# A change to a kernel

A Trainium2 kernel in raw Bass. Each change is traced through the code before it is run; then its result is given, and at the end why.

## The inputs

From the reference program:

~~~python
D_MODEL = 1024
BATCH = 1
SEQ = 256
DEPTH = 1
DEC_BATCH = 1
DEC_SEQ = 64
PAST_LEN = 128
CHUNK = 64
QBLOCK = 128
GLA_HEADS = 4
GLA_DK = D_MODEL // 8
GLA_DV = D_MODEL // 4
GLA_LOW_RANK = 16
GLA_TAU = 16.0
SB_HEADS = 16
SB_DH = D_MODEL // SB_HEADS
N_GROUPS = 4
EXPERTS_PER_GROUP = 8
N_EXPERTS = N_GROUPS * EXPERTS_PER_GROUP
TOP_K_IN_GROUP = 2
EXPERT_FF = D_MODEL // 2
DEEPNORM_ALPHA = (2.0 * DEPTH) ** 0.25
DEEPNORM_BETA = (8.0 * DEPTH) ** -0.25
LN_EPS = 1e-5
GLA_QK = GLA_HEADS * GLA_DK
GLA_V = GLA_HEADS * GLA_DV
SB_W = SB_HEADS * SB_DH
IN_SPLITS = (GLA_QK, GLA_QK, GLA_V, GLA_V, GLA_LOW_RANK, SB_W, SB_W, SB_W, D_MODEL, D_MODEL)
IN_WIDTH = sum(IN_SPLITS)
IN_OFFSETS = tuple(int(o) for o in np.cumsum(IN_SPLITS)[:-1])
kernel_name = "streaming_gla_stickbreak_hmoe"
~~~

The reference program's inputs, by name, type and shape:

~~~text
x_prompt: float32 [1, 256, 1024]
x_sample: float32 [1, 64, 1024]
cache_sb_k: float32 [1, 1, 128, 16, 64]
cache_sb_v: float32 [1, 1, 128, 16, 64]
state_gla: float32 [1, 1, 4, 128, 256]
c_prompt: float32 [1, 1024]
c_sample: float32 [1, 1024]
w_cond: float32 [1, 1024, 6144]
b_cond: float32 [1, 6144]
w_in: float32 [1, 1024, 8208]
w_gla_a2: float32 [1, 16, 512]
b_gla_a: float32 [1, 512]
gla_norm_g: float32 [1, 4, 256]
w_branch_a: float32 [1, 1024, 1024]
w_branch_b: float32 [1, 1024, 1024]
w_out: float32 [1, 1024, 1024]
ln1_g: float32 [1, 1024]
ln1_b: float32 [1, 1024]
w_group: float32 [1, 1024, 4]
b_group: float32 [1, 4]
w_router: float32 [1, 1024, 32]
b_router: float32 [1, 32]
w_exp_gate: float32 [1, 32, 1024, 512]
w_exp_up: float32 [1, 32, 1024, 512]
w_exp_down: float32 [1, 32, 512, 1024]
ln2_g: float32 [1, 1024]
ln2_b: float32 [1, 1024]
~~~

## The kernel

This version passes the check below. Parts that the changes do not touch are left out, as marked.

~~~python
from contextlib import ExitStack
import concourse.bass as bass
from concourse import mybir
F32 = mybir.dt.float32
F32R = mybir.dt.float32r
BF16 = mybir.dt.bfloat16
I32 = mybir.dt.int32
ALU = mybir.AluOpType
ACT = mybir.ActivationFunctionType
AXX = mybir.AxisListType.X
P = 128
D = 1024
KT = D // P
SEQ, DSEQ, PAST = 256, 64, 128
T = SEQ + DSEQ
TR = (128, 128, 64)
TC = (slice(0, 128), slice(128, 256), slice(256, 320))
GH, DK, DV = 4, 128, 256
# ... lines 19 to 21 left out
E = NG * EPG
# ... lines 23 to 28 left out
FAR = 1e4
SKIP = 100000
SLOTS = 64
OVER = (2 * T) // SLOTS
ROUNDS = -(-T // SLOTS) - 1
CB = 512
CW = KT * CB
DENSE_RING = 2
HI_SLOT, COND_SLOT = 2, 3
RING = 9
LAST_ORDER = (0, 2, 1)
LEVELS = 8
SLOT_TURNS = (0, 11, 22, 32, 43, 54)
OUT_SLOTS = (7, 8)
EXTRA_SLOT = RING
NORM_BANKS = ((3, 4), (5, 6), (3, 4))
# ... lines 45 to 47 left out
def projection_groups():
    groups, chunks, turns = [], [], []
    def chunk(matrix, col, slot=None):
# ... lines 51 to 53 left out
    def cond(c, slot=None):
# ... lines 55 to 61 left out
    def project(name, i, matrix, first, engine="act"):
# ... lines 63 to 73 left out
    for name, first, n in (("qa", 0, 4), ("ka", 512, 4), ("va", 1024, 8)):
# ... lines 75 to 77 left out
    for name, first in (("qb", 3088), ("kb", 4112), ("vb", 5136)):
# ... lines 79 to 82 left out
    for name, first in (("ga", 2048), ("gta", 6160), ("gtb", 7184)):
# ... lines 84 to 97 left out
GROUPS, DENSE = projection_groups()
ND = len(DENSE)
PROJ_BANKS = 3
PROJECTIONS = [n for n, g in enumerate(GROUPS) if g[0] not in EXTRA + ("lra", "out")]
def group_index(name, i):
    return [g[:2] for g in GROUPS].index((name, i))
def taken_count(upto, engine):
    return sum(g[2] == engine for g in GROUPS[:upto + 1])
def build(nc, a, out):
    ctx = ExitStack()
    with ctx:
        def sb(name, shape, dt=F32, stack=ctx):
            return stack.enter_context(nc.sbuf_tensor(name, shape, dt))
        def sem(name):
            return ctx.enter_context(nc.semaphore(name))
        ident = sb("ident", [P, P])
        ones = sb("ones", [P, P])
# ... lines 115 to 118 left out
        ident_b = sb("ident_b", [P, P], BF16)
        mask_sb = sb("mask_sb", [P, 512], BF16)
        slot_iota = sb("slot_iota", [P, 3 * SLOTS])
        e_iota = sb("e_iota", [P, 3, E])
# ... lines 123 to 129 stand in the diff
        silu_c = sb("silu_c", [P, KT, 32])
        mod = sb("mod", [P, 6 * KT, 2])
# ... lines 132 to 226 left out
        h2T = sb("h2T", [P, KT, T], F32, s3)
# ... lines 228 to 231 left out
        x1 = sb("x1", [P, 3, D])
# ... lines 233 to 235 left out
        ones_b = sb("ones_b", [P, P], BF16)
        tri_b = sb("tri_b", [P, P], BF16)
# ... lines 238 to 243 left out
        oh2 = sb("oh2", [P, 3, E])
        chosen = sb("chosen", [P, 3, E], BF16)
        pos = sb("pos", [P, 3, E])
        val = sb("val", [P, 3, E])
        rep = sb("rep", [P, 3, ROUNDS, E], BF16)
# ... lines 249 to 253 left out
        onehot = sb("onehot", [P, 3, 2 * SLOTS])
        pcol = sb("pcol", [P, 3])
        vcol = sb("vcol", [P, 3, 4])
# ... lines 257 to 261 left out
        xrow = [sb(f"xrow{i}", [P, CB]) for i in range(3)]
        xg = hf[:, 1, 0:CB].rearrange("p (q c s) -> p q c s", q=4, c=2)
        gs = hf[:, 0, 0:FF]
        xg_first = gf_rows[:, 0, 0:CB].rearrange("p (q c s) -> p q c s", q=4, c=2)
# ... lines 266 to 283 stand in the diff
            h_dve h_act h_pool hi_ready lo_ready lra_hi lra_lo h_moved ob_hi_ready ob_lo_ready cond_in
            proj_ready taken_act taken_dve xla_ps la_ready b_ps b_ready dec_ready exp_ready pd_ready lev_ps
            lev_taken lev_added kd_ready ke_ready ke_t ket_ready st_ps st_ready qe_ready go_ps go_ready ck_t
# ... lines 287 to 295 stand in the diff
        chunk_in = [sem(f"chunk_in{i}") for i in range(RING + 1)]
# ... lines 297 to 299 left out
            def add(self, ins):
                self.n += 1
                return ins.then_inc(self.s, 1)
            def done(self):
                self.eng.wait_ge(self.s, self.n)
# ... lines 305 to 307 left out
        def arrived(i):
            slot = DENSE[i][2]
# ... lines 310 to 312 left out
        def expert_use(s, turn):
            before = sum(c[2] == s for c in DENSE) if s != COND_SLOT else 0
# ... lines 315 to 323 left out
        def fin_bank(t, c):
            return bank[((0, 4), (2, 6), (7, 5))[t][c]][0:TR[t], :]
        block = ctx.enter_context(nc.Block())
        @block.sync
        def _(sp):
            def expert_chunk(e, q, slot):
                s = chunk_in[slot]
                dst = ring[slot]
# ... lines 332 to 342 left out
            def freed(i):
                before = [n for n in range(i) if DENSE[n][2] == DENSE[i][2]]
                if DENSE[i][2] == EXTRA_SLOT:
                    return freed(i - 1)
                if DENSE[i][2] in OUT_SLOTS:
                    return group_index("bb", KT - 1) + 1
# ... lines 349 to 355 stand in the diff
                    sp.wait_ge(*consumed(before[-1]))
# ... lines 357 to 368 stand in the diff
            sp.wait_ge(S["stored"], 32)
            expert_chunk(1, 0, 6)
            sp.wait_ge(*consumed(ND - 2))
            expert_chunk(0, 1, 1)
            expert_chunk(1, 1, 7)
            sp.wait_ge(*consumed(ND - 1))
# ... lines 375 to 410 left out
                sp.sem_inc(S["sp_passed"], 1)
# ... lines 412 to 425 left out
        def _(pool):
            ch = Chain(pool, S["pool_chain"])
            def select(t, pattern, base, cm, fill, op=ALU.is_ge):
                ch.done()
                ch.add(pool.affine_select(out=t, in_=t, compare_op=op, fill=fill, base=base, pattern=pattern,
                                          channel_multiplier=cm))
# ... lines 432 to 436 left out
            select(ident[:, :], [[-1, P]], 0, 1, 1.0, ALU.not_equal)
            ch.done()
# ... lines 439 to 445 stand in the diff
            select(neg_tri[:, :], [[-1, P]], 0, 1, 0.0)
            select(tri_strict[:, :], [[1, P]], -1, -1, 0.0)
            select(tri_tau[:, 0:P], [[1, P]], 0, -1, 0.0)
# ... lines 449 to 455 stand in the diff
                view = levels[:, n, :].rearrange("p (b c) -> p b c", c=size)
# ... lines 457 to 489 left out
            def rest(upto):
                while rests[0] < min(upto, len(PROJECTIONS)):
                    n = rests[0]
                    slot, c = DENSE[GROUPS[PROJECTIONS[n]][3]][2], slice((n % 4) * P, (n % 4 + 1) * P)
# ... lines 494 to 524 left out
            pool.dma_start(x1[:, 0:2, :], a["x_prompt"][0].rearrange("(t p) d -> p t d", p=P)).then_inc(S["x1_in"], 16)
            pool.dma_start(x1[0:64, 2, :], a["x_sample"][0]).then_inc(S["x1_in"], 16)
# ... lines 527 to 529 left out
            rest(PROJECTIONS.index(group_index("ba", 0)) + 4)
            pool.dma_start(b_route[:, 0:NG], a["b_group"][0].partition_broadcast(P)).then_inc(S["x1_in"], 16)
            pool.dma_start(b_route[:, NG:NG + E], a["b_router"][0].partition_broadcast(P)).then_inc(S["x1_in"], 16)
# ... lines 533 to 538 stand in the diff
                    pool.wait_ge(S["xg_t"], n - 2)
                if not isinstance(n, int):
# ... lines 541 to 576 left out
            pool.wait_ge(S["plan_ready"], 1)
# ... lines 578 to 582 left out
                pool.nop()
# ... lines 584 to 599 stand in the diff
                pool.wait_ge(S["normed_first"], c + 1)
                pool.tensor_tensor(x1[:, 0, h], x1[:, 0, h], ln2[:, 0, h], ALU.mult).then_inc(S["scaled_first"], 1)
                pool.wait_ge(S["scaled_first"], c + 1)
                pool.tensor_tensor(x1[:, 0, h], x1[:, 0, h], ln2[:, 1, h], ALU.add).then_inc(S["fin_ready0"], 1)
        @block.scalar
        def _(act):
# ... lines 606 to 616 left out
            def take(name, i):
# ... lines 618 to 638 left out
                elif name in ("vat", "vbt"):
                    dst = va if name == "vat" else vb
                    X.activation(dst[:, 0:2, i * P:i * P + P], src[:, 0:2 * P].rearrange("p (t d) -> p t d", t=2), ACT.Copy)
                    ins = X.activation(dst[0:64, 2, i * P:i * P + P], src[0:64, 2 * P:3 * P], ACT.Copy)
                else:
                    dst = {"ga": ga, "gta": gta, "gtb": gtb}[name]
# ... lines 645 to 664 left out
            def modulate(k):
                for g_, c in ((0, slice(0, SEQ)), (1, slice(SEQ, T))):
                    ch.add(X.activation(htmp[k][:, c], htmp[k][:, c], ACT.Identity, bias=mod[:, k, g_:g_ + 1],
                                        scale=mod[:, KT + k, g_:g_ + 1]))
# ... lines 669 to 776 left out
            first = PROJECTIONS.index(g[0])
# ... lines 778 to 800 left out
            for j in range(KT):
# ... lines 802 to 808 left out
                X.activation(m_hi[:, j, :], gta[:, j, :], ACT.Copy).then_inc(S["m_hi_ready"], 1)
            high_out(7)
# ... lines 811 to 817 stand in the diff
                last.then_inc(S["h2_act"], 1)
            def modulated_rows(n):
                t, c = divmod(n, 2)
                act.wait_ge(S["hb_t"], n + 1)
                dst = hf[0:TR[t], t, :].rearrange("r (b p q) -> r p b q", b=2, q=4)[:, 64 * c:64 * c + 64]
# ... lines 823 to 848 left out
            def silu(n, gs=gs):
# ... lines 850 to 864 stand in the diff
# ... lines 865 to 868 left out
            for e in range(3 + (E - 7) // 3 * 3, E - 1):
                silu(e)
                if e + 2 in slot_rows:
                    act.wait_ge(S["slots_ps"], e + 5 - E)
                    X.activation(slot_rows[e + 2], bank[7][:, 0:T], ACT.Copy).then_inc(S["slots_ready"], 1)
# ... lines 874 to 886 left out
            for i, t in enumerate(LAST_ORDER):
                act.wait_ge(S["nrm_sum"], 9 + i)
                deviation(t, 1)
                if i == 1:
                    act.wait_ge(S["shift_ready"], 1)
                    for c in range(2):
                        X.activation(x1[:, 0, c * CB:c * CB + CB], fin_bank(0, c), ACT.Identity, bias=shift[:, 0:1],
                                     scale=rstd[:, 0:1]).then_inc(S["normed_first"], 1)
            for t in (2, 0, 1):
                act.wait_ge(*((S["fin_ready"], LAST_ORDER.index(t)) if t else (S["fin_ready0"], 2)))
                dst = out["y_prompt"][0][t * P:t * P + P, :] if t < 2 else out["y_sample"][0]
# ... lines 898 to 900 left out
        def _(pe):
# ... lines 902 to 923 left out
            def idle_products(b, count):
                for _ in range(count):
                    mm(b[:, :], ident_b[:, :], mask_sb[:, :], start=True, stop=True)
# ... lines 927 to 1150 left out
            def turn_keys(n):
                t, c = divmod(n, 2)
                b = bank[5 + n % 3]
                if n >= 3:
                    pe.wait_ge(S["kb_tok"], n - 2)
                elif n == 0:
                    pe.wait_ge(S["w_ready"], SH)
# ... lines 1158 to 1170 stand in the diff
                feat(ob_hi, ob_lo, None if i else "ob_lo_ready")
# ... lines 1172 to 1179 stand in the diff
                    pe.wait_ge(S["oa_ready"], i - 1)
                else:
                    pe.wait_ge(S["o_taken"], KT)
                for t in range(3):
# ... lines 1184 to 1193 stand in the diff
                if n < 2:
# ... lines 1195 to 1229 left out
            pe.wait_ge(S["taken_dve"], taken_count(group_index("out", 5), "dve"))
# ... lines 1231 to 1234 left out
            turn_modulated(1)
# ... lines 1236 to 1242 stand in the diff
            for n in range(2, 6):
                turn_modulated(n)
            def first_rows():
                pe.wait_ge(S["hb_ready"], 6)
                pe.wait_ge(S["onehot_ready"], 1)
# ... lines 1248 to 1253 left out
            def index(n):
                pe.wait_ge(S["onehot_ready"], n + 1)
                pe.wait_ge(S["vcol_ready"], n + 1)
                if not isinstance(n, int) or n:
                    pe.wait_ge(S["sidx_ready"], n)
                if isinstance(n, int) and n in slot_rows:
                    if n == E - 1:
                        pe.wait_ge(S["slots_ready"], 1)
                    for t in range(3):
                        m = TR[t]
                        last = nc.tensor.transpose(bank[7][:, TC[t]], onehot[0:m, t, :], ident[0:m, 0:m])
                    last.then_inc(S["slots_ps"], 1)
                for t in range(3):
# ... lines 1267 to 1291 stand in the diff
                    pe.sem_inc(S["pe_passed"], 1)
                quarters = xrow[b][:, :].rearrange("r (p q) -> r q p", q=4)
# ... lines 1294 to 1296 left out
            def gate_up(n, s, turn, xg=xg, ks=range(KT)):
                pe.wait_ge(S["xg_ready"], n + 1)
                pe.wait_ge(chunk_in[s], turn(s))
                pe.wait_ge(chunk_in[s + 1], turn(s + 1))
                for k in ks:
                    for q in range(2):
                        last = mm(bank[1][64 * q:64 * q + 64, :], xg[:, k % 4, k // 4, :],
                                  ring[s + q][:, k * FF:k * FF + FF], start=(k == 0), stop=(k == KT - 1),
                                  skip_group_check=True)
# ... lines 1306 to 1338 left out
            pe.wait_ge(S["flag_ready"], 1)
            mm(bank[4][:, 0:1], tri_strict[:, :], flags[:, 0:1], start=True, stop=True).then_inc(S["xr_ps"], 1)
            gate_up(0, 0, use_0, xg_first, range(KT // 2, KT))
            pe.wait_ge(S["pick_ready"], 1)
# ... lines 1343 to 1355 stand in the diff
            down(0, 0, use_0)
# ... lines 1357 to 1366 left out
            def add_rows(e, t, start, stop):
                pe.wait_ge(S["ys_ready"], e + 1)
                pe.wait_ge(S["slots_ready"], e + 3 - E)
                for c in range(2):
                    half = slice(64 * c, 64 * c + 64)
                    last = mm(fin_bank(t, c), slot_rows[e][half, TC[t]], ystage[e % 3][half, :], start=start, stop=stop,
                              skip_group_check=True)
                return last
# ... lines 1375 to 1378 left out
            with pe.If(n_over > 0):
# ... lines 1380 to 1385 left out
                    down(i + E, 0, use)
# ... lines 1387 to 1401 stand in the diff
            ch = Chain(dve, S["dve_chain"])
# ... lines 1403 to 1440 left out
                V.tensor_scalar(mod[:, 32:40, :], mod[:, 32:40, :], 1.0, None, ALU.add).then_inc(S["mod_ready"], 1)
# ... lines 1442 to 1450 left out
            for j in range(2):
# ... lines 1452 to 1457 left out
                first = KT + 4 * j
# ... lines 1459 to 1600 left out
                V.tensor_copy(kbtok[0:TR[t], t, c * 512:c * 512 + 512], bank[5 + n % 3][0:TR[t], :]).then_inc(S["kb_tok"], 1)
# ... lines 1602 to 1608 left out
            dve.wait_ge(S["taken_act"], taken_count(group_index("ct", 11), "act"))
            take_mod(16, 32)
            ch.add(V.tensor_copy(ones_b[:, :], ones[:, :]))
            ch.add(V.tensor_copy(tri_b[:, :], tri_strict[:, :]))
            ch.add(V.memset(lg[:, :, :], 0.0))
# ... lines 1614 to 1624 stand in the diff
                    .then_inc(S["oa_lo_ready"], 1)
            def out_rest(q):
                dve.wait_ge(S["wo_hi"], q + 1)
                raw, hi, lo = out_piece(q)
                V.tensor_tensor(lo, raw, hi.bitcast(F32), ALU.subtract).then_inc(S["wo_lo"], 1)
            def m_rest(j):
# ... lines 1631 to 1650 stand in the diff
                V.scalar_tensor_tensor(out=ga[:, j, :], in0=bank[3 + j % 2][:, 0:T], scalar=cols[:, 64 + j:65 + j],
                                       in1=ga[:, j, :], op0=ALU.mult, op1=ALU.mult).then_inc(S["oa_ready"], 1)
# ... lines 1653 to 1659 stand in the diff
                dve.wait_ge(S["proj_ready"], n + 1)
                ins = V.tensor_tensor(gta[:, j, :], bank[n % PROJ_BANKS][:, 0:T], gta[:, j, :], ALU.mult)
                ins.then_inc(S["taken_dve"], 1)
                dve.wait_ge(S["taken_dve"], KT + j + 1)
# ... lines 1664 to 1675 left out
                V.tensor_tensor(hf[0:m, t, h], bank[n % PROJ_BANKS][0:m, :], gm_rows[0:m, t // 2, h], ALU.mult)                    .then_inc(S["taken_dve"], 1)
# ... lines 1677 to 1692 left out
            def mixed(t, n):
# ... lines 1694 to 1696 left out
                tile_stats(3 + t, x1[0:TR[t], t, :], TR[t]).then_inc(S["nrm_sum"], 1)
            def normed(t, n):
                m = TR[t]
# ... lines 1700 to 1705 stand in the diff
# ... lines 1706 to 1716 left out
# ... lines 1717 to 1724 stand in the diff
            V.tensor_tensor(lg[0:DSEQ, 2, :], bank[0][0:DSEQ, 80:80 + NG + E], b_route[0:DSEQ, :], ALU.add)\
                .then_inc(S["lg_ready"], 1)
            dve.wait_ge(S["lg_ready"], 2)
            def op(ins):
                ch.add(ins)
                ch.done()
            gl, el = lg[:, :, 0:NG], lg[:, :, NG:NG + E]
            def wide(col, n):
                return col.unsqueeze(2).to_broadcast([P, 3, n])
# ... lines 1734 to 1740 left out
            V.tensor_tensor(r4[0][:, :, :], gl, wide(r1[:, 0, :], NG), ALU.subtract).then_inc(S["ex_in"], 1)
            op(V.tensor_scalar(r4[2][:, :, :], r4[3][:, :, :], 1.0, -NEG, ALU.subtract, ALU.mult))
            selm, tmp32, oh1 = (r[:, :, :] for r in r32)
            for t in range(3):
                ch.add(V.tensor_tensor(r32[0][:, t, :].rearrange("p (g e) -> p g e", g=NG),
                                       lg[:, t, NG:NG + E].rearrange("p (g e) -> p g e", g=NG),
                                       r4[2][:, t, :].unsqueeze(2).to_broadcast([P, NG, EPG]), ALU.add))
            ch.done()
            first_max(selm, e_iota[:, :, :], E, r1[:, 1, :], tmp32, oh1)
# ... lines 1750 to 1772 stand in the diff
                else:
                    V.tensor_scalar(pcol[:, :], src, shift, None, ALU.subtract).then_inc(S["pcol_ready"], 1)
                dve.wait_ge(S["pcol_ready"], n + 1)
                for t in range(3):
                    last = V.tensor_scalar(onehot[:, t, :], slot_iota[:, SLOTS - turn:3 * SLOTS - turn], pcol[:, t:t + 1], None, ALU.is_equal)
                last.then_inc(S["onehot_ready"], 1)
            def indexed(n, r):
                dve.wait_ge(S["index_ps"], n + 1)
# ... lines 1781 to 1796 stand in the diff
            def gated(n, gs=gs):
                dve.wait_ge(S["gs_ready"], n + 1)
                V.tensor_tensor(gs[0:SLOTS, :], gs[SLOTS:P, :], bank[1][SLOTS:P, :], ALU.mult).then_inc(S["hrow_ready"], 1)
            def turned(n):
                dve.wait_ge(S["he_t"], n + 1)
                V.tensor_copy(he[:, :, :].rearrange("p f s -> p (f s)"), bank[6][:, 0:FT * SLOTS]).then_inc(S["he_ready"], 1)
            def step(n, r, b, before, ahead=True):
# ... lines 1804 to 1808 left out
# ... lines 1809 to 1815 stand in the diff
# ... lines 1816 to 1821 left out
            shares(0).then_inc(S["vcol_ready"], 1)
            op(V.tensor_copy(q_rep[:, :], q_iota[:, 1:2].to_broadcast([P, P])))
# ... lines 1824 to 1829 stand in the diff
            gathered(0, xg_first)
            one_hots(1, 1, None, SLOT_TURNS[1])
            indexed(1, 1)
            dve.wait_ge(S["xr_ps"], 1)
            op(V.tensor_copy(flags[:, 1:2], bank[4][:, 0:1]))
            V.tensor_scalar(pick[:, :], x_iota[:, :], flags[:, 1:2], flags[:, 0:1], ALU.is_equal, ALU.mult)\
                .then_inc(S["pick_ready"], 1)
            dve.wait_ge(S["plan_ps"], 1)
# ... lines 1838 to 1840 left out
            V.tensor_copy(plan_i[0:1, 2 * OVER:2 * OVER + 1], bank[4][0:1, 128:129]).then_inc(S["plan_ready"], 1)
            one_hots(2, 2, None, SLOT_TURNS[2])
            gated(0, gs_first)
# ... lines 1844 to 1852 stand in the diff
            rows_out(0, 0, 0, None)
            step(1, 3, 1, None)
            step(2, 4, 2, None)
            with dve.Fori(0, (E - 3) // 6) as it:
                for r in range(3, 9):
# ... lines 1858 to 1869 stand in the diff
            with dve.If(n_over > 0):
                rows_out(E - 1, (E - 1) % 6, (E - 1) % 3, (E - 1) // 3)
                dve.wait_ge(S["scattered0"], 16 * USES[0])
                with dve.Fori(0, n_over) as i:
                    e = dve.value_load(plan_i[0:1, bass.ds(i, 1)], min_val=0, max_val=E - 1)
                    dve.wait_ge(S["scattered2"], i * 16 + 16 * USES[2])
                    one_hots(i + E, e, first_slot[:, bass.ds(i, 1)], 0)
                    indexed(i + E, 0)
                    gathered(i + E)
# ... lines 1879 to 1889 stand in the diff
                dve.wait_ge(S["fin_ps"], i + 1)
                for c in range(2):
                    ch.add(V.bn_stats(stats[0:m, t, 6 * c:6 * c + 6], fin_bank(t, c)))
                ch.done()
                V.bn_aggr(mv[0:m, t, :], stats[0:m, t, :]).then_inc(S["nrm_sum"], 1)
            def final_rows(i, t):
                m = TR[t]
                dve.wait_ge(S["nrm_sum"], 9 + i)
                for c in range(2):
                    h = slice(c * CB, c * CB + CB)
                    ch.add(V.scalar_tensor_tensor(out=x1[0:m, t, h], in0=fin_bank(t, c), scalar=mv[0:m, t, 0:1],
                                                  in1=ln2[0:m, 0, h], op0=ALU.subtract, op1=ALU.mult))
# ... lines 1902 to 1907 stand in the diff
            reciprocal(9, 0, 1)
            V.tensor_scalar(shift, mv[:, 0:1, 0], rstd[:, 0:1], -1.0, ALU.mult, ALU.mult).then_inc(S["shift_ready"], 1)
            dve.wait_ge(S["ln2_in"], 32)
# ... lines 1911 to 1935 left out
~~~

## The check

Each version is built for the chip and then run in the instruction-level simulator with its race detector on. The run must end, and the outputs must be finite and agree with the reference within bounds. A version can fail by a data race, a semaphore race, a deadlock, NaN or inf, wrong values, a read of memory that it has not written, or a refusal by the build. The simulator fills memory that was never written with NaN and refuses most reads of bytes that still belong to an earlier tile.

## Change 1, to the kernel above

~~~diff
--- before.py
+++ after.py
@@ -123,7 +123,6 @@
         g_iota = sb("g_iota", [P, 3, NG])
         tokval = sb("tokval", [P, 3])
         half_base = sb("half_base", [P, 1])
-        valid = sb("valid", [P, 3])
         q_iota = sb("q_iota", [P, 2])
         x_iota = sb("x_iota", [P, OVER])
         cols = sb("cols", [P, 72])
@@ -266,18 +265,18 @@
         gs_first = gf_rows[:, 0, CB:CB + FF]
         ystage = [sb(f"ystage{i}", [P, CB]) for i in range(3)]
         he = sb("he", [P, FT, SLOTS])
-        diag = ystage[1]
+        gate_cols = ystage[1]
         gate_slot = hf[:, 2, 0:512]
         slot_rows = {E - 2: hf[:, 1, CB:CB + T], E - 1: hf[:, 0, CB:CB + T]}
         zero_rows = gf_rows[:, 0, 0:CB]
         shift = mv[:, 8:9, 0]
         gate_base, gate_step = gf_rows[:, 1, 0:CB], gf_rows[:, 1, CB:2 * CB]
-        gate_diag = (ystage[0], ystage[1], ystage[2], gate_step)
         share_all = r32[0]
         gm_rows = gf_rows
         comb = [ring[3 + t // 2][:, (t % 2) * 2 * D:(t % 2 + 1) * 2 * D] for t in range(3)]
         ln2 = ring[5][:, 0:2 * D].rearrange("p (a d) -> p a d", a=2)
         ybuf = nc.dram_tensor("expert_rows", [4 * T, CB], F32, kind="Internal").ap()
+        gate_buf = nc.dram_tensor("gate_rows", [4, D], F32, kind="Internal").ap()
         hbuf = nc.dram_tensor("expert_inputs", [2 * T, CB], F32, kind="Internal").ap()
         bank = [ctx.enter_context(nc.psum_tensor(f"bank{i}", [P, 512], F32)) for i in range(8)]
         names = """const_ready rows_in x_in lra_in misc_in vecs_in x1_in cols_t silu_ready mod_ready xn_ready xn_t xt_ready
@@ -287,9 +286,9 @@
             ck_ready z_ready l_ready sp_ready rest_ready w_ready o_ready o_taken kb_t kb_tok on_ready on_t
             wo_hi wo_lo oa_ready oa_hi_ready oa_lo_ready sig_ready m_ready m_hi_ready m_lo_ready norm_ready
             norm_t hf_out gathered0 gathered1 gathered2 sidx_ready h2_dve h2_act lg_ps lg_ready ex_in ex_out rank_in rank_ps rep_in count_ps hb_t hb_ready
-            flag_ready xr_ps pick_ready plan_ps plan_ready gfr_in gfr_ps gf_ready onehot_ready
+            flag_ready xr_ps pick_ready plan_ps plan_ready gfr_ps gf_ready gates_stored attn_gate_in expert_gate_in onehot_ready
             first_ps first_in half_ps half_in xg_t xg_ready gu_ps gs_ready hrow_ready he_t he_ready down_ps ys_ready scattered0
-            scattered1 scattered2 index_ps gate_in gate_ps gate_copied gate_ready gate_chosen x1_scaled slots_ps slots_ready sp_passed ln2_in base_part base_ready0 base_ready normed_first scaled_first fin_ps comb_in0 comb_in1 comb_in2 vcol_ready
+            scattered1 scattered2 index_ps gate_ready gate_chosen x1_scaled slots_ps slots_ready sp_passed ln2_in base_part base_ready0 base_ready normed_first scaled_first fin_ps comb_in0 comb_in1 comb_in2 vcol_ready
             pcol_ready shift_ready fin_ready0 fin_ready stored act_chain dve_chain pool_chain gla_stored rstd_ready nrm_sum pe_passed
             pool_passed""".split()
         S = {n: sem(n) for n in names}
@@ -349,7 +348,9 @@
                 if DENSE[i][2] == COND_SLOT and len(before) == 1:
                     return group_index("ga", 0)
                 return consumed(before[-1])[1] if before else 0
-            for i in sorted(range(ND), key=freed):
+            def turn(i):
+                return freed(i) - (1.5 if DENSE[i][0] == "cond" and DENSE[i][2] == COND_SLOT else 0)
+            for i in sorted(range(ND), key=turn):
                 name, c0, slot = DENSE[i]
                 before = [n for n in range(i) if DENSE[n][2] == slot]
                 if before:
@@ -357,12 +358,19 @@
                 if slot == COND_SLOT and len(before) == 1:
                     sp.wait_ge(S["go_ps"], 6)
                     sp.wait_ge(S["st_ready"], 4)
+                if slot == OUT_SLOTS[0]:
+                    sp.wait_ge(S["gf_ready"], 1)
+                    sp.dma_start(gate_buf.rearrange("n (j c) -> j n c", c=P), gate_cols[0:KT, :].rearrange("j (n c) -> j n c", c=P))\
+                        .then_inc(S["gates_stored"], 16)
                 if slot in OUT_SLOTS:
                     sp.wait_ge(S["proj_ready"], group_index("bb", KT - 1) + 1)
                     sp.wait_ge(S["on_t"], KT)
                 src = SRC[name].rearrange("(k p) n -> p k n", p=P)[:, :, c0:c0 + CB]
                 dst = cond_slot if slot == COND_SLOT else ring[slot]
                 sp.dma_start(dst[:, :].rearrange("p (k n) -> p k n", k=KT), src).then_inc(arrived(i)[0], 16)
+            sp.wait_ge(S["gates_stored"], 16)
+            for g_ in range(2):
+                sp.dma_start(gm_rows[:, g_, :], gate_buf[g_, :].partition_broadcast(P)).then_inc(S["attn_gate_in"], 16)
             sp.wait_ge(S["proj_ready"], group_index("ba", KT - 1) + 1)
             expert_chunk(0, 0, 0)
             expert_chunk(2, 2, 5)
@@ -439,7 +447,7 @@
             pool.nop().then_inc(S["const_ready"], 1)
             for t, v in ((ones[:, :], 1.0), (neg_ones[:, :], -1.0),
                          (neg_tri[:, :], -1.0), (tri_strict[:, :], 1.0), (tri_tau[:, :], 1.0 / TAU),
-                         (ident_b[:, :], 0.0), (mask_sb[:, :], 0.0), (valid[:, :], 1.0),
+                         (ident_b[:, :], 0.0), (mask_sb[:, :], 0.0),
                          (levels[:, :, :], 1.0)):
                 ch.add(pool.memset(t, v))
             select(ident_b[:, :], [[-1, P]], 0, 1, 1.0, ALU.not_equal)
@@ -449,7 +457,6 @@
             for c in (0, 256):
                 select(mask_sb[:, c:c + P], [[1, P]], -1, -1, NEG)
             select(mask_sb[:, 448:512], [[1, 64]], -1, -1, NEG)
-            select(valid[:, 2:3], [[0, 1]], 63, -1, 0.0)
             select(levels[:, 0, :], [[-1, P]], 0, 1, 0.0, ALU.is_equal)
             for n in range(1, LEVELS):
                 size = 2 ** n
@@ -533,6 +540,11 @@
             rest(len(PROJECTIONS))
             pool.dma_start(ln1[:, 0, :], a["ln1_g"][0].partition_broadcast(P)).then_inc(S["vecs_in"], 16)
             pool.dma_start(ln1[:, 1, :], a["ln1_b"][0].partition_broadcast(P)).then_inc(S["vecs_in"], 16)
+            pool.wait_ge(S["taken_dve"], taken_count(group_index("out", 5), "dve"))
+            for c in range(2):
+                for g_, dst in enumerate((gate_base, gate_step)):
+                    pool.dma_start(dst[64 * c:64 * c + 64, :], gate_buf[2 + g_, c * CB:c * CB + CB].partition_broadcast(64))\
+                        .then_inc(S["expert_gate_in"], 16)
             def gather(n, r, b, before):
                 pool.wait_ge(S["sidx_ready"], n + 1)
                 if before:
@@ -584,16 +596,12 @@
             with pool.Else():
                 pool.nop()
             pool.wait_ge(S["gu_ps"], E - 2)
-            ch.add(pool.memset(comb[2][SLOTS:P, 0:D], 0.0))
+            pool.memset(comb[2][SLOTS:P, 0:D], 0.0).then_inc(S["base_ready"], 1)
+            pool.wait_ge(S["x1_scaled"], 2)
+            pool.wait_ge(S["comb_in1"], 16)
+            ch.add(pool.tensor_tensor(comb[1][:, 0:D], comb[1][:, 0:D], comb[1][:, D:2 * D], ALU.add))
             ch.done()
-            pool.wait_ge(S["x1_scaled"], 3)
-            for t in LAST_ORDER[1:]:
-                m = TR[t]
-                pool.wait_ge(S[f"comb_in{t}"], 16)
-                ch.add(pool.tensor_tensor(comb[t][0:m, 0:D], comb[t][0:m, 0:D], comb[t][0:m, D:2 * D], ALU.add))
-                ch.done()
-                pool.tensor_tensor(comb[t][0:m, 0:D], comb[t][0:m, 0:D], x1[0:m, t, :], ALU.add)\
-                    .then_inc(S["base_ready"], 1)
+            pool.tensor_tensor(comb[1][:, 0:D], comb[1][:, 0:D], x1[:, 1, :], ALU.add).then_inc(S["base_ready"], 1)
             pool.wait_ge(S["ln2_in"], 32)
             for c in range(2):
                 h = slice(c * CB, c * CB + CB)
@@ -811,7 +819,7 @@
             def modulated(t, c):
                 g_, m = t // 2, TR[t]
                 act.wait_ge(S["norm_t"], 2 * t + c + 1)
-                for j in range(4):
+                for j in range(2 if t == 2 else 0, 4):
                     k = 4 * c + j
                     last = X.activation(h2T[:, k, TC[t]], bank[NORM_BANKS[t][c]][:, j * P:j * P + m], ACT.Identity,
                                         bias=mod[:, 24 + k, g_:g_ + 1], scale=mod[:, 32 + k, g_:g_ + 1])
@@ -850,15 +858,7 @@
                 act.wait_ge(S["gu_ps"], n + 1)
                 X.activation(gs[SLOTS:P, :], bank[1][0:SLOTS, :], ACT.Silu).then_inc(S["gs_ready"], 1)
             act.wait_ge(S["first_ps"], 1)
-            X.activation(xrow[0][:, :], bank[2][:, :], ACT.Copy).then_inc(S["first_in"], 1)
-            for n in range(4):
-                g_, c = divmod(n, 2)
-                for i in range(4):
-                    last = X.activation(gate_diag[n][:, i * P:i * P + P], ident[:, :], ACT.Copy,
-                                        scale=mod[:, 40 + 4 * c + i, g_:g_ + 1])
-                last.then_inc(S["gate_in"], 1)
-            act.wait_ge(S["gate_ps"], 1)
-            X.activation(gate_base, bank[0][:, :], ACT.Copy).then_inc(S["gate_copied"], 1)
+            X.activation(xrow[0][:, 0:256], bank[2][:, 0:256], ACT.Copy).then_inc(S["first_in"], 1)
             silu(0, gs_first)
             act.wait_ge(S["hf_out"], 48)
             for e in range(1, 3):
@@ -1158,13 +1158,13 @@
                 for j in range(4):
                     last = nc.tensor.transpose(b[0:TR[t], j * P:j * P + P], kb[:, 4 * c + j, TC[t]], ident[:, :])
                 last.then_inc(S["kb_t"], 1)
-            def gate_rows(n):
-                pe.wait_ge(S["gfr_in"], n + 1)
-                if n == 0:
-                    pe.wait_ge(S["kb_tok"], 6)
-                else:
-                    pe.wait_ge(S["gf_ready"], n)
-                mm(bank[5][:, :], ones[:, :], diag[:, :], start=True, stop=True).then_inc(S["gfr_ps"], 1)
+            def gate_turn():
+                pe.wait_ge(S["mod_ready"], 3)
+                pe.wait_ge(S["kb_tok"], 6)
+                for n in range(4):
+                    first = (16, 40)[n // 2]
+                    last = nc.tensor.transpose(bank[5][0:KT, n * P:n * P + P], mod[:, first:first + KT, n % 2], ident[:, :])
+                last.then_inc(S["gfr_ps"], 1)
             for n in range(3):
                 turn_keys(n)
             for i in range(KT):
@@ -1172,8 +1172,8 @@
                 if i == 0:
                     for n in range(3, 6):
                         turn_keys(n)
-                if i in (2, 4, 6):
-                    gate_rows(i // 2 - 1)
+                if i == 2:
+                    gate_turn()
                 if i == 0:
                     pe.wait_ge(S["on_ready"], 1)
                 if i >= 2:
@@ -1184,10 +1184,9 @@
                     n = TR[t]
                     last = nc.tensor.transpose(bank[3 + i % 2][:, TC[t]], on[0:n, t, i * P:i * P + P], ident[0:n, 0:n])
                 last.then_inc(S["on_t"], 1)
-            gate_rows(3)
             for i in range(KT):
                 feat(oa_hi, oa_lo, None if i else "oa_lo_ready")
-            pe.wait_ge(S["gf_ready"], 4)
+            pe.wait_ge(S["gf_ready"], 1)
             for n in range(6):
                 t, c = divmod(n, 2)
                 b = free_bank()[0:TR[t], :]
@@ -1236,7 +1235,7 @@
             pe.wait_ge(S["h2_act"], 4)
             logits(1)
             turn_norm(2)
-            idle_products(bank[1], 6)
+            idle_products(bank[1], 3)
             pe.wait_ge(S["h2_dve"], 1)
             pe.wait_ge(S["h2_act"], 5)
             logits(2)
@@ -1267,25 +1266,25 @@
                     m = TR[t]
                     last = mm(bank[5][:, 0:4], onehot[0:m, t, :], vcol[0:m, t, :], start=(t == 0), stop=(t == 2))
                 last.then_inc(S["index_ps"], 1)
-            idle_products(bank[3], 16)
+            idle_products(bank[3], 9)
             pe.wait_ge(S["rank_in"], 1)
             for t in range(3):
                 r = bank[1][:, E * t:E * t + E]
                 for u in range(t):
                     mm(r, ones_b[:, :], chosen[:, u, :], start=(u == 0), stop=False)
-                last = mm(r, tri_b[:, :], chosen[:, t, :], start=(t == 0), stop=True)
+                last = mm(r, tri_b[0:TR[t], :], chosen[0:TR[t], t, :], start=(t == 0), stop=True)
             last.then_inc(S["rank_ps"], 1)
             idle_products(bank[3], 4)
             first_rows()
             index(0)
             pe.wait_ge(S["rep_in"], 1)
             for t in range(3):
-                last = mm(bank[6][:, 0:1], rep[:, t, :, :].rearrange("p j e -> p (j e)"),
-                          ones_b[:, 0:1], start=(t == 0), stop=(t == 2))
+                last = mm(bank[6][:, 0:1], rep[0:TR[t], t, :, :].rearrange("p j e -> p (j e)"),
+                          ones_b[0:TR[t], 0:1], start=(t == 0), stop=(t == 2))
             last.then_inc(S["count_ps"], 1)
             def turn_rows(n, b, uses):
                 if isinstance(n, int) and n == 0:
-                    pe.wait_ge(S["first_in"], 1)
+                    pe.wait_ge(S["first_in"], 2)
                 else:
                     pe.wait_ge(S[f"gathered{b}"], uses - 16 if b == 0 else uses)
                 if not isinstance(n, int):
@@ -1343,13 +1342,6 @@
             mm(bank[4][:, 64:64 + OVER], q_rep[:, :], pick[:, :], start=True, stop=True)
             mm(bank[4][0:1, 96:96 + OVER], q_iota[:, 0:1], pick[:, :], start=True, stop=True)
             mm(bank[4][0:1, 128:129], flags[:, 0:1], ones[:, 0:1], start=True, stop=True).then_inc(S["plan_ps"], 1)
-            pe.wait_ge(S["lg_ready"], 2)
-            for g_ in range(2):
-                pe.wait_ge(S["gate_in"], 2 * g_ + 2)
-                for c in range(2):
-                    last = mm(bank[7 * g_][64 * c:64 * c + 64, :], ones[:, 0:64], gate_diag[2 * g_ + c][:, :], start=True,
-                              stop=True, skip_group_check=True)
-                last.then_inc(S["gate_ps"], 1)
             index(2)
             turn_hidden(0, gs_first)
             turn_rows(1, 1, 16)
@@ -1387,15 +1379,22 @@
                 pe.nop()
             with pe.Else():
                 pe.nop()
-            for t in LAST_ORDER:
-                m = TR[t]
-                if t:
-                    add_rows(E - 2, t, True, False)
-                pe.wait_ge(*((S["base_ready"], LAST_ORDER.index(t)) if t else (S["base_ready0"], 1)))
+            def add_base(t, stop):
+                pe.wait_ge(S["base_ready0" if t != 1 else "base_ready"], (1, 2, 2)[t])
+                if t == 2:
+                    pe.wait_ge(S["base_ready"], 1)
                 for c in range(2):
-                    mm(fin_bank(t, c), ident[:, 0:m], comb[t][:, c * CB:c * CB + CB], start=False, stop=False,
-                       skip_group_check=True)
-                add_rows(E - 1, t, False, True).then_inc(S["fin_ps"], 1)
+                    last = mm(fin_bank(t, c), ident[:, 0:TR[t]], comb[t][:, c * CB:c * CB + CB], start=False, stop=stop,
+                              skip_group_check=True)
+                return last
+            add_rows(E - 2, 2, True, False)
+            add_base(0, False)
+            add_rows(E - 1, 0, False, True).then_inc(S["fin_ps"], 1)
+            add_rows(E - 1, 2, False, False)
+            add_base(2, True).then_inc(S["fin_ps"], 1)
+            add_rows(E - 2, 1, True, False)
+            add_rows(E - 1, 1, False, False)
+            add_base(1, True).then_inc(S["fin_ps"], 1)
         @block.vector
         def _(dve):
             V = nc.vector
@@ -1614,11 +1613,6 @@
             ch.add(V.memset(vcol[:, :, 3], 0.0))
             ch.done()
             ch.add(V.memset(vcol[:, 2, 3:4], 1.0))
-            def diagonals(n):
-                g_, c = divmod(n, 2)
-                V.tensor_tensor(diag[:, :].rearrange("p (j i) -> p j i", j=4), ident[:, :].unsqueeze(1).to_broadcast([P, 4, P]),
-                                mod[:, 16 + 4 * c:20 + 4 * c, g_].unsqueeze(2).to_broadcast([P, 4, P]), ALU.mult)\
-                    .then_inc(S["gfr_in"], 1)
             def oa_rest(j):
                 dve.wait_ge(S["oa_hi_ready"], j + 1)
                 V.tensor_tensor(oa_lo[:, j, :], ga[:, j, :], oa_hi[:, j, :].bitcast(F32), ALU.subtract)\
@@ -1631,20 +1625,15 @@
                 dve.wait_ge(S["m_hi_ready"], j + 1)
                 V.tensor_tensor(m_lo[:, j, :], gta[:, j, :], m_hi[:, j, :].bitcast(F32), ALU.subtract)\
                     .then_inc(S["m_lo_ready"], 1)
-            def take_gate_rows(n):
-                g_, c = divmod(n, 2)
-                dve.wait_ge(S["gfr_ps"], n + 1)
-                V.tensor_copy(gm_rows[:, g_, c * 512:c * 512 + 512], bank[5][:, :]).then_inc(S["gf_ready"], 1)
-            diagonals(0)
             dve.wait_ge(S["sig_ready"], 1)
             g0 = group_index("bb", 0)
             for j in range(KT):
                 n = g0 + j
                 dve.wait_ge(S["proj_ready"], n + 1)
                 V.tensor_tensor(gtb[:, j, :], bank[n % PROJ_BANKS][:, 0:T], gtb[:, j, :], ALU.mult).then_inc(S["taken_dve"], 1)
-                if j in (3, 5, 7):
-                    take_gate_rows((j - 3) // 2)
-                    diagonals((j - 1) // 2)
+                if j == 3:
+                    dve.wait_ge(S["gfr_ps"], 1)
+                    V.tensor_copy(gate_cols[0:KT, :], bank[5][0:KT, :]).then_inc(S["gf_ready"], 1)
                 if j == 0:
                     dve.wait_ge(S["sig_ready"], 2)
                 dve.wait_ge(S["on_t"], j + 1)
@@ -1653,7 +1642,6 @@
                 if j:
                     oa_rest(j - 1)
             oa_rest(KT - 1)
-            take_gate_rows(3)
             dve.wait_ge(S["sig_ready"], 3)
             for j in range(KT):
                 n = g0 + KT + j
@@ -1700,6 +1688,7 @@
                 reciprocal(n, 3 + t, 1)
                 V.tensor_scalar(x2n[0:m, t, :], x1[0:m, t, :], mv[0:m, 3 + t, 0:1], rstd[0:m, 3 + t:4 + t],
                                 ALU.subtract, ALU.mult).then_inc(S["norm_ready"], 1)
+            dve.wait_ge(S["attn_gate_in"], 32)
             residual(0, 0)
             residual(0, 1)
             dve.wait_ge(S["vecs_in"], 32)
@@ -1717,8 +1706,13 @@
             V.tensor_tensor(lg[:, 0:2, :], bank[0][:, 0:80].rearrange("p (t n) -> p t n", t=2)[:, :, 0:NG + E],
                             b_route[:, :].unsqueeze(1).to_broadcast([P, 2, NG + E]), ALU.add).then_inc(S["lg_ready"], 1)
             dve.wait_ge(S["norm_t"], 5)
-            for k in range(4):
-                last = V.tensor_scalar(h2T[:, k, TC[2]], bank[NORM_BANKS[2][0]][:, k * P:k * P + TR[2]],
+            ch.add(V.tensor_tensor(h2T[:, 0:4, TC[2]], bank[NORM_BANKS[2][0]][:, :].rearrange("p (k n) -> p k n", k=4)[:, :, 0:TR[2]],
+                                   mod[:, 32:36, 1].unsqueeze(2).to_broadcast([P, 4, TR[2]]), ALU.mult))
+            ch.done()
+            V.tensor_tensor(h2T[:, 0:4, TC[2]], h2T[:, 0:4, TC[2]], mod[:, 24:28, 1].unsqueeze(2).to_broadcast([P, 4, TR[2]]), ALU.add)
+            dve.wait_ge(S["norm_t"], 6)
+            for k in range(4, 6):
+                last = V.tensor_scalar(h2T[:, k, TC[2]], bank[NORM_BANKS[2][1]][:, (k - 4) * P:(k - 4) * P + TR[2]],
                                        mod[:, 32 + k, 1:2], mod[:, 24 + k, 1:2], ALU.mult, ALU.add)
             last.then_inc(S["h2_dve"], 1)
             dve.wait_ge(S["lg_ps"], 3)
@@ -1750,23 +1744,26 @@
             op(V.scalar_tensor_tensor(out=selm, in0=oh1, scalar=2 * NEG, in1=selm, op0=ALU.mult, op1=ALU.add))
             first_max(selm, e_iota[:, :, :], E, r1[:, 2, :], tmp32, oh2[:, :, :])
             V.tensor_tensor(r1[:, 4, :], r1[:, 2, :], r1[:, 1, :], ALU.subtract).then_inc(S["ex_in"], 1)
-            op(V.tensor_tensor(chosen[:, :, :], oh1, oh2[:, :, :], ALU.add))
-            V.tensor_tensor(chosen[:, :, :], chosen[:, :, :], wide(valid[:, :], E), ALU.mult).then_inc(S["rank_in"], 1)
+            V.tensor_tensor(chosen[:, :, :], oh1, oh2[:, :, :], ALU.add).then_inc(S["rank_in"], 1)
             dve.wait_ge(S["rank_in"], 1)
             op(V.tensor_scalar(vcol[:, :, 1], tokval[:, :], 0.5, -SKIP / 2, ALU.mult, ALU.add))
             op(V.tensor_tensor(val[:, :, :], oh2[:, :, :], wide(tokval[:, :], E), ALU.add))
             dve.wait_ge(S["rank_ps"], 1)
-            op(V.scalar_tensor_tensor(out=pos[:, :, :], in0=chosen[:, :, :], scalar=-FAR,
-                                      in1=bank[1][:, 0:3 * E].rearrange("p (t e) -> p t e", t=3), op0=ALU.mult, op1=ALU.add))
+            ranks = bank[1][:, 0:3 * E].rearrange("p (t e) -> p t e", t=3)
+            V.scalar_tensor_tensor(out=pcol[:, :], in0=chosen[:, :, 0], scalar=-FAR, in1=ranks[:, :, 0], op0=ALU.mult,
+                                   op1=ALU.add).then_inc(S["pcol_ready"], 1)
+            dve.wait_ge(S["pcol_ready"], 1)
+            for t in range(3):
+                last = V.tensor_scalar(onehot[:, t, :], slot_iota[:, SLOTS:3 * SLOTS], pcol[:, t:t + 1], None, ALU.is_equal)
+            last.then_inc(S["onehot_ready"], 1)
+            V.tensor_copy(vcol[:, :, 0], val[:, :, 0])
+            op(V.scalar_tensor_tensor(out=pos[:, :, :], in0=chosen[:, :, :], scalar=-FAR, in1=ranks, op0=ALU.mult, op1=ALU.add))
             def shares(e):
                 return V.tensor_copy(vcol[:, :, 2], share_all[:, :, bass.ds(e, 1)].rearrange("p t e -> p (t e)"))
             def one_hots(n, e, shift, turn):
-                if not isinstance(n, int) or n:
-                    dve.wait_ge(S["index_ps"], n)
-                last = V.tensor_copy(vcol[:, :, 0], val[:, :, bass.ds(e, 1)].rearrange("p t e -> p (t e)"))
-                if not isinstance(n, int) or n:
-                    last = shares(e)
-                    last.then_inc(S["vcol_ready"], 1)
+                dve.wait_ge(S["index_ps"], n)
+                V.tensor_copy(vcol[:, :, 0], val[:, :, bass.ds(e, 1)].rearrange("p t e -> p (t e)"))
+                shares(e).then_inc(S["vcol_ready"], 1)
                 src = pos[:, :, bass.ds(e, 1)].rearrange("p t e -> p (t e)")
                 if shift is None:
                     V.tensor_copy(pcol[:, :], src).then_inc(S["pcol_ready"], 1)
@@ -1781,16 +1778,20 @@
                 V.tensor_copy(share[r][:, :], bank[5][:, 2:4])
                 V.tensor_scalar(sidx[r][:, :], bank[5][:, 0:2], 2.0, half_base[:, 0:1], ALU.mult, ALU.add)\
                     .then_inc(S["sidx_ready"], 1)
-            def rows_out(n, r, b, before):
+            def choose_gate(n, r):
                 dve.wait_ge(S["sidx_ready"], n + 1)
                 V.scalar_tensor_tensor(out=gate_slot, in0=gate_step, scalar=share[r][:, 1:2], in1=gate_base, op0=ALU.mult,
                                        op1=ALU.add).then_inc(S["gate_chosen"], 1)
+            def weigh_rows(n, r, b, before):
                 dve.wait_ge(S["gate_chosen"], n + 1)
                 dve.wait_ge(S["down_ps"], n + 1)
                 if before is not None:
                     dve.wait_ge(S[f"scattered{b}"], before * 16)
                 V.scalar_tensor_tensor(out=ystage[b][:, :], in0=bank[3][:, :], scalar=share[r][:, 0:1], in1=gate_slot,
                                        op0=ALU.mult, op1=ALU.mult).then_inc(S["ys_ready"], 1)
+            def rows_out(n, r, b, before):
+                choose_gate(n, r)
+                weigh_rows(n, r, b, before)
             def gathered(n, xg=xg):
                 dve.wait_ge(S["xg_t"], n + 1)
                 V.tensor_copy(xg[:, :, :, :].rearrange("p q c s -> p (q c s)"), bank[2][:, :]).then_inc(S["xg_ready"], 1)
@@ -1809,7 +1810,6 @@
                 turned(n)
                 gathered(n + 1)
                 rows_out(n, (r + 4) % 6, b, before)
-            one_hots(0, 0, None, SLOT_TURNS[0])
             dve.wait_ge(S["ex_out"], 2)
             op(V.tensor_reduce(r1[:, 6, :], r4[1][:, :, :], AXX, ALU.add))
             op(V.tensor_scalar(r1[:, 7, :], r1[:, 5, :], 1.0, None, ALU.add))
@@ -1824,6 +1824,8 @@
             for t in range(3):
                 last = V.tensor_copy(rep[:, t, :, :], chosen[:, t, :].unsqueeze(1).to_broadcast([P, ROUNDS, E]))
             last.then_inc(S["rep_in"], 1)
+            dve.wait_ge(S["first_ps"], 1)
+            V.tensor_copy(xrow[0][:, 256:CB], bank[2][:, 256:CB]).then_inc(S["first_in"], 1)
             indexed(0, 0)
             dve.wait_ge(S["count_ps"], 1)
             V.tensor_tensor(flags[:, 0:1], bank[6][:, 0:1], q_iota[:, 1:2], ALU.is_gt).then_inc(S["flag_ready"], 1)
@@ -1844,9 +1846,8 @@
             indexed(2, 2)
             turned(0)
             gathered(1)
-            dve.wait_ge(S["gate_copied"], 1)
-            dve.wait_ge(S["gate_ps"], 2)
-            V.tensor_tensor(gate_step, bank[7][:, :], gate_base, ALU.subtract).then_inc(S["gate_ready"], 1)
+            dve.wait_ge(S["expert_gate_in"], 64)
+            V.tensor_tensor(gate_step, gate_step, gate_base, ALU.subtract).then_inc(S["gate_ready"], 1)
             dve.wait_ge(S["gate_ready"], 1)
             dve.wait_ge(S["hf_out"], 48)
             dve.wait_ge(S["first_ps"], 1)
@@ -1858,12 +1859,13 @@
                     step(it * 6 + r, (r + 2) % 6, r % 3, it * 2 + r // 3)
             for e in range(3 + (E - 3) // 6 * 6, E - 1):
                 step(e, (e + 2) % 6, e % 3, e // 3, e < E - 2)
-            def rebase_first():
-                dve.wait_ge(S["x1_scaled"], 1)
-                dve.wait_ge(S["comb_in0"], 16)
-                V.tensor_tensor(comb[0][:, 0:D], comb[0][:, 0:D], comb[0][:, D:2 * D], ALU.add).then_inc(S["base_part"], 1)
-                dve.wait_ge(S["base_part"], 1)
-                V.tensor_tensor(comb[0][:, 0:D], comb[0][:, 0:D], x1[:, 0, :], ALU.add).then_inc(S["base_ready0"], 1)
+            def rebase(i, t):
+                m = TR[t]
+                dve.wait_ge(S["x1_scaled"], t + 1)
+                dve.wait_ge(S[f"comb_in{t}"], 16)
+                V.tensor_tensor(comb[t][0:m, 0:D], comb[t][0:m, 0:D], comb[t][0:m, D:2 * D], ALU.add).then_inc(S["base_part"], 1)
+                dve.wait_ge(S["base_part"], i + 1)
+                V.tensor_tensor(comb[t][0:m, 0:D], comb[t][0:m, 0:D], x1[0:m, t, :], ALU.add).then_inc(S["base_ready0"], 1)
             n_over = dve.value_load(plan_i[0:1, 2 * OVER:2 * OVER + 1], min_val=0, max_val=OVER)
             gated(E - 1)
             turned(E - 1)
@@ -1879,11 +1881,12 @@
                     gated(i + E)
                     turned(i + E)
                     rows_out(i + E, 0, 2, i + USES[2])
-                rebase_first()
+                rebase(0, 0)
                 dve.nop()
             with dve.Else():
-                rebase_first()
-                rows_out(E - 1, (E - 1) % 6, (E - 1) % 3, (E - 1) // 3)
+                choose_gate(E - 1, (E - 1) % 6)
+                rebase(0, 0)
+                weigh_rows(E - 1, (E - 1) % 6, (E - 1) % 3, (E - 1) // 3)
                 dve.nop()
             def final_stats(i, t):
                 m = TR[t]
@@ -1902,6 +1905,7 @@
                 reciprocal(9 + i, t, 1)
                 V.scalar_tensor_tensor(out=x1[0:m, t, :], in0=x1[0:m, t, :], scalar=rstd[0:m, t:t + 1], in1=ln2[0:m, 1, :],
                                        op0=ALU.mult, op1=ALU.add).then_inc(S["fin_ready"], 1)
+            rebase(1, 2)
             final_stats(0, 0)
             final_stats(1, 2)
             dve.wait_ge(S["nrm_sum"], 9)
~~~

### Trace

1. Hunks in order.
- `valid` is dropped. `diag` becomes `gate_cols` (ystage[1]), `gate_diag` goes, and DRAM `gate_buf` [4, 1024] is added.
- Semaphores: `gfr_in gate_in gate_ps gate_copied` go; `gates_stored attn_gate_in expert_gate_in` come.
- SP: new sort key `turn`, a store of gate_cols, and two broadcast loads into gm_rows.
- Pool: mask select removed, four broadcast loads into gate_base and gate_step, tail now rebases comb[1] only.
- ACT: modulated(2, 1) does two of four blocks, the first-rows copy covers columns 0:256, gate diagonals removed.
- PE: `gate_turn` on bank 5, fewer idle products, rank and count cut to TR rows, `first_in` 2, gate matmuls on banks 0 and 7 removed, tail reordered.
- DVE: one gate copy, split h2T, early one-hots for expert 0, columns 256:512 of the first rows, choose/weigh split, rebase of tiles 0 and 2.

2. Without `valid`, are rows 64..127 of tile 2 counted? `lg` is memset to 0.0, so those rows hold finite one-hots. The rank uses `tri_b[0:TR[t], :]` with `chosen[0:TR[t], t, :]`, that is K=64 for t=2, and earlier tiles u are 0 or 1, which are full. The count uses `rep[0:TR[t], ...]` (4*32 = 128 columns) against `ones_b[0:TR[t], 0:1]`. The index matmul already took `onehot[0:m]`. No junk row is contracted.

3. `gate_turn`: n=0,1 transpose mod[:, 16:24, g] and n=2,3 mod[:, 40:48, g], each [128, 8] to [8, 128] at columns 0, 128, 256, 384 of bank 5. All 512 columns of 8 partitions are written before `V.tensor_copy(gate_cols[0:KT, :], bank[5][0:KT, :])`. `kb_tok` 6 frees bank 5. The `mod_ready` 3 producer is partly left out; the printed last increment follows the +1 on mod 32:40, and `take_mod(16, 32)` precedes this section.

4. Can that handshake lock? PE issues gate_turn at i=2 after feat(2). DVE waits for `gfr_ps` at j=3, after proj_ready of group 3, so the transposes are already issued. PE first waits `gf_ready` 1 after its loops. No cycle.

5. The store: source [8, 4, 128] and destination "n (j c) -> j n c" agree; gate_buf row n, element j*128+c, is mod[c, first+j, g]. Rows 0,1 are the attention gates and 2,3 the expert gates. SP waits `gf_ready` before the store and `gates_stored` 16 before loading gm_rows. DVE waits `attn_gate_in` 32, the full two DMAs, before residual(0, 0). The gm_rows overwrite follows DVE's j=3 through gf_ready, so it is no earlier than the first old write. ystage[1] is next written long after that chain.

6. Does SP reach those loads? Slots 7 and 8 are for the out chunks, whose freed value is group bb 7 + 1. The loop's waits are on consumptions earlier than residual, and gf_ready comes before bb 7. The key shifted by 1.5 issues a cond chunk slightly earlier; its own `consumed` wait remains, and the shift is uniform within the cond slot, so slot order holds. Chunks put behind it that refill a slot just freed are used later. The exact group list is left out.

7. Expert gates: Pool waits `taken_dve` through out 5, so every read of gm_rows is complete, and that is ordered behind gate_buf's store via attn_gate_in. Four DMAs fill 64 partitions by 512 each, covering 128 partitions of both halves. DVE waits 64 = 4*16, then subtracts in place. The values match the old ones-times-diagonal products.

8. First rows: ACT reads `bank[2][:, 0:256]` while DVE reads `bank[2][:, 256:CB]`, both after `first_ps` 1. Are two engines on one bank unordered? Yes. The PSUM page of the Trainium skill counts even ScalarE read against VectorE read in one bank and quadrant as a collision on silicon. The check is a simulator with a race detector; these accesses are both reads, they change no PSUM byte, and their destinations are disjoint. PE reuses bank 2 only after `first_in` 2, one from each engine. As a memory race this is not one; as a bank conflict it stays a risk.

9. h2T tile 2: DVE now reads bank 4 blocks 0,1 and ACT blocks 2,3 after norm_t 6. Again read with read, with disjoint h2T columns (k=4,5 and 6,7). PE waits h2_dve 1 and h2_act 5. The in-place multiply-add has `ch.done()` between its halves. Same residual risk as step 8.

10. Early one-hots: pcol comes from chosen and ranks column 0, with `pcol_ready` 1 waited before use. slot_iota[64:192] equals turn 0. vcol column 0 precedes `shares(0)`, whose vcol_ready gates index(0). one_hots(1) waits index_ps 1 and pcol_ready 2, so counts stay aligned.

11. PE tail: `add_rows(E - 2, 2, True, False)` writes banks 7 and 5 after slots_ready 1. Could ACT still be reading bank 7 for expert E-1? That copy is issued after silu(E-3), and silu(E-1) follows it on ACT's FIFO. PE's turn and down for E-1 need silu(E-1) via gs_ready, hrow_ready and he_ready, and that work comes ahead of the tail. Bank 5 likewise: indexed(E-1) precedes gated(E-1) on DVE, as does any overflow index before its gated. Closed by order.

12. Tail counts: base_ready0 is 1 for tile 0 and 2 for tile 2. base_ready is 1 after the memset of comb[2] rows 64:128 and 2 after comb[1]. add_base(2) waits both, so K=128 rows are all initialised. fin_ps goes 1 (tile 0), 2 (tile 2), 3 (tile 1), matching LAST_ORDER. DVE performs rebase(1, 2) before final_stats(0, 0), so PE is fed; rebase waits base_part 2. In Else, choose_gate(E-1), rebase, weigh_rows keep gate_chosen and ys_ready at one increment each.

13. Removing `lg_ready` 2 with the gate matmuls leaves bank 0 untouched until the tail, and rank_in already follows it. Bank 7 loses an early user only.

14. Data paths, counts and layouts agree. The riskiest access is the paired ACT and DVE read of bank 2 (and bank 4). It closes for data through `pe.wait_ge(S["first_in"], 2)` and the h2 waits, and would fail only if the detector flags read against read. The forecast is a pass, with a data-race report as the main alternative.

Verdict before the run: it passes the check (chance of passing: 62 in 100).

### Result

The version failed with a data race.

~~~text
PsumBankConflict: PSUM bank conflict (core 0): DVE READ(bank4) and the earlier Activation READ(bank4) both use PSUM bank 4, partitions 0-31, and nothing orders them: the earlier instruction is Activation instruction #389 and engine DVE is only synchronized with Activation instructions through #384.
Prior Instruction I-1684 : ACT Activation out=[dt.float32@h2T_set+2496:[[2560, 128], [1, 64]]] in=[dt.float32@bank4_set+384:[[512, 128], [1, 64]], dt.float32@mod_set+63:[[96, 128], [1, 1]], dt.float32@mod_set+79:[[96, 128], [1, 1]], 0] func=ActivationFunctionType.Identity  update:S[h2_act]++1
Current Instruction I-6711 : DVE TensorScalarPtr wait:S[norm_t]>=6 out=[dt.float32@h2T_set+1536:[[2560, 128], [1, 64]]] in=[dt.float32@bank4_set:[[512, 128], [1, 64]], dt.float32@mod_set+73:[[96, 128], [1, 1]], dt.float32@mod_set+57:[[96, 128], [1, 1]]] op0=AluOpType.mult reverse0=False op1=AluOpType.add reverse1=False apply_transpose=False is_tensor_scalar_addr=False is_scalar_tensor_tensor=False is_tensor_tensor_scan=False negate_second_output=False 
~~~

## Trying a fix

Step 9 found this access but took it as harmless between reads. Message: DVE's `norm_t` 6 wait leaves its bank 4 read unordered with Activation #389. Step 8 has the same slip in bank 2. Each pair needs a wait; ACT's existing increments, `h2_act` 5 and `first_in` 1, supply them.

~~~diff
--- before.py
+++ after.py
@@ -1712,4 +1712,5 @@
             V.tensor_tensor(h2T[:, 0:4, TC[2]], h2T[:, 0:4, TC[2]], mod[:, 24:28, 1].unsqueeze(2).to_broadcast([P, 4, TR[2]]), ALU.add)
             dve.wait_ge(S["norm_t"], 6)
+            dve.wait_ge(S["h2_act"], 5)
             for k in range(4, 6):
                 last = V.tensor_scalar(h2T[:, k, TC[2]], bank[NORM_BANKS[2][1]][:, (k - 4) * P:(k - 4) * P + TR[2]],
@@ -1826,4 +1827,5 @@
             last.then_inc(S["rep_in"], 1)
             dve.wait_ge(S["first_ps"], 1)
+            dve.wait_ge(S["first_in"], 1)
             V.tensor_copy(xrow[0][:, 256:CB], bank[2][:, 256:CB]).then_inc(S["first_in"], 1)
             indexed(0, 0)
~~~

DVE now reads banks 4 and 2 only after ACT's last read of each. ACT reaches those reads after `norm_t` 6 and `first_ps` 1, which need nothing DVE does later, so no cycle is visible. DVE's own `first_in` increment follows its wait, so the count is unambiguous. The left-out ACT lines could hide a dependence, and the reordered tail has not run yet. A pass is the likelier outcome. Chance of passing: 77 in 100.

The patched version failed with a data race.

~~~text
RaceCondition: Serialization hazard (Pool instruction with Q7 core 0 writing SBUF partitions 64-79 then Pool instruction with Q7 core 4 writing SBUF partitions 64-79): the earlier instruction is Pool instruction #270 and engine Pool is only synchronized with Pool instructions through #257 when the current instruction issues; two Q7 cores both reading, or both writing, the same 16 SBUF partitions at the same time can corrupt data and hang the Pool engine (seen on trn2 hardware). Make the Pool engine wait for the earlier instruction's completion before it issues the current one.
Earlier instruction:
I-865 :  PL Memset wait:S[gu_ps]>=30 out=[dt.float32@ring4_set+262144:[[4096, 64], [1, 1024]]] mode=Const constant=0  update:S[base_ready]++1
Current instruction:
[cut]
~~~

### A second try, on top of the first

The conflict at bank 4 is gone; another fault that it hid now shows, in Pool's tail. The earlier instruction, #270, is `pool.memset(comb[2][SLOTS:P, 0:D], 0.0)`. Pool's Q7 cores are counted from the operand's start partition, so core 0 serves partitions 64-79 there. The next printed compute instruction, the addition on `comb[1]`, starts at partition 0 and gives 64-79 to core 4. The message cuts that instruction off. Change 1 moved the memset out of the chain, where `ch.done()` had waited for it, and now signals only `base_ready`. The remaining `ch.done()` comes after the addition, and the waits on `x1_scaled` and `comb_in1` do not count the memset. Pool has to wait for `base_ready` 1 before the addition. The later tail instructions all start at partition 0.

~~~diff
--- before.py
+++ after.py
@@ -598,4 +598,5 @@
             pool.wait_ge(S["gu_ps"], E - 2)
             pool.memset(comb[2][SLOTS:P, 0:D], 0.0).then_inc(S["base_ready"], 1)
+            pool.wait_ge(S["base_ready"], 1)
             pool.wait_ge(S["x1_scaled"], 2)
             pool.wait_ge(S["comb_in1"], 16)
~~~

The wait counts the memset's own increment, so Pool cannot issue the addition while core 0 still writes partitions 64-79. The memset depends on nothing after it, so no deadlock arises. Pool's second `base_ready` increment is ordered after the first with or without this wait, so PE's wait for 1 stays sound. The rest of the reordered tail may still hide a fault in PE or DVE, but its printed counts and banks agree. Chance of passing: 82 in 100.

The patched version passed the check.

The last run confirms that the added waits satisfy the check; the patched version was not run on a chip. The patch cures both faults and keeps the split of banks 4 and 2. It gives up the overlap of ACT's and DVE's reads there, and Pool's overlap of the memset with the addition. No run tested the `first_in` wait alone, so its need is not proven by a run.

## Why change 1 failed

Two engines may not access one PSUM bank and quadrant unordered, reads included. Before the change, DVE took bank 3 and ACT bank 4, and ACT alone took the first rows from bank 2.

The second fault follows another rule: the GPSIMD page of the Trainium skill says that consecutive Pool instructions are no barrier between Q7 cores. Cores are counted from the operand's start partition, so operands with different starts can put two cores on the same partitions where their ranges overlap, even when they share no byte, as with `comb[2]` and `comb[1]` here. The old `ch.done()` after the memset protected these lines.

Results on hardware can be wrong when the bank reads overlap: the PSUM page of the Trainium skill measures ScalarE read against VectorE read in one bank and quadrant, disjoint columns included, as `PSUM_COLLISION`, with colliding readers mostly getting wrong data. This kernel on a chip is not run.

The trace in hindsight. Step 9 found the failing pair and dismissed it: "Again read with read, with disjoint h2T columns", "Same residual risk as step 8". Step 8 had cited the PSUM page's collision rule, then assumed that the detector counts only accesses that change bytes. The printed check says "a data race" without limiting it to writes. The waits quoted in step 9 order PE after both readers, not the readers with each other. Step 14 left the verdict resting on that untested assumption; the Pool hazard was a second way to fail.

Step 8's pair on bank 2 is, by the printed waits, the same kind of fault. The first run stopped at bank 4 and the next already had a wait for it, so no run reported it. The patched version keeps the pair and orders it through `first_in` 1.

Step 12 read the memset's `base_ready` increment only as PE's signal for initialised rows. It did not ask what still held Pool's own next instruction behind the memset once that `ch.done()` was gone.

To carry over. When a change splits the evacuation of one PSUM bank between ScalarE and VectorE, check that, where both touch the same 32-partition quadrant, a wait orders the two engines with each other; reads against reads count, and disjoint columns or a consumer that waits for both does not help.
